# A change to a kernel

A Trainium2 kernel in raw Bass. Each change is traced through the code before it is run; then its result is given, and at the end why.

## The inputs

From the reference program:

~~~python
D_MODEL = 1024
BATCH = 1
SEQ = 256
DEPTH = 2
N_GMLP_GROUPS = 8
GMLP_GROUP_DIM = 64
GMLP_WIDTH = N_GMLP_GROUPS * GMLP_GROUP_DIM
CHUNK = 128
N_SB_HEADS = 8
SB_HEAD_DIM = 64
SB_WIDTH = N_SB_HEADS * SB_HEAD_DIM
SB_BLOCK = 128
EVEN_IN_WIDTH = 2 * GMLP_WIDTH + 3 * SB_WIDTH
EVEN_MIX_WIDTH = GMLP_WIDTH + SB_WIDTH
CONV_WIDTH = D_MODEL
CONV_K = 3
N_GROUPS = 4
EXPERTS_PER_GROUP = 8
N_EXPERTS = N_GROUPS * EXPERTS_PER_GROUP
EXPERT_TOP_K = 2
EXPERT_FF = 512
EPS = 1e-6
N_EVEN = (DEPTH + 1) // 2
N_ODD = DEPTH // 2
kernel_name = "hybrid_gmlp_stickbreak_shortconv_hmoe"
_drawn_inputs = setup_inputs
def setup_inputs(seed: int = 0) -> dict:
    key = jax.random.key(seed)
    ks = jax.random.split(key, 18)
    f32 = jnp.float32
    nrm = lambda k, shape, scale: jax.random.normal(k, shape, f32) * scale
    return {
        "x": jax.random.normal(ks[0], (BATCH, SEQ, D_MODEL), f32),
        "even_w_in": nrm(ks[1], (N_EVEN, D_MODEL, EVEN_IN_WIDTH), D_MODEL ** -0.5),
        "even_w_out": nrm(ks[2], (N_EVEN, EVEN_MIX_WIDTH, D_MODEL), EVEN_MIX_WIDTH ** -0.5),
        "gmlp_w_s": nrm(ks[3], (N_EVEN, N_GMLP_GROUPS, CHUNK, CHUNK), CHUNK ** -0.5),
        "gmlp_b_s": 1.0 + nrm(ks[4], (N_EVEN, N_GMLP_GROUPS, CHUNK), 0.1),
        "gmlp_v_gain": 1.0 + nrm(ks[5], (N_EVEN, N_GMLP_GROUPS, GMLP_GROUP_DIM), 0.05),
        "odd_w_in": nrm(ks[6], (N_ODD, D_MODEL, 3 * CONV_WIDTH), D_MODEL ** -0.5),
        "odd_conv_w": nrm(ks[7], (N_ODD, CONV_K, CONV_WIDTH), CONV_K ** -0.5),
        "odd_w_out": nrm(ks[8], (N_ODD, CONV_WIDTH, D_MODEL), CONV_WIDTH ** -0.5),
        "norm_mix": 1.0 + nrm(ks[9], (DEPTH, D_MODEL), 0.05),
        "norm_ffn": 1.0 + nrm(ks[10], (DEPTH, D_MODEL), 0.05),
        "router_group": nrm(ks[11], (DEPTH, D_MODEL, N_GROUPS), D_MODEL ** -0.5),
        "router_expert": nrm(ks[12], (DEPTH, N_GROUPS, D_MODEL, EXPERTS_PER_GROUP), D_MODEL ** -0.5),
        "w_gate": nrm(ks[13], (DEPTH, N_EXPERTS, D_MODEL, EXPERT_FF), D_MODEL ** -0.5),
        "w_up": nrm(ks[14], (DEPTH, N_EXPERTS, D_MODEL, EXPERT_FF), D_MODEL ** -0.5),
        "w_down": nrm(ks[15], (DEPTH, N_EXPERTS, EXPERT_FF, D_MODEL), EXPERT_FF ** -0.5),
        "norm_final": 1.0 + nrm(ks[16], (D_MODEL,), 0.05),
    }
def setup_inputs(seed=0):
    import zlib
    import numpy as np
    out = dict(_drawn_inputs(seed))
    spreads = {}
    factors = {}
    for name, (base, spread) in spreads.items():
        noise = np.random.default_rng([zlib.crc32(name.encode()), seed]).standard_normal(out[name].shape)
        drawn = base * np.exp(spread * noise) if base else spread * noise
        out[name] = __import__('jax').numpy.asarray(drawn.astype(out[name].dtype))
    for name, factor in factors.items():
        out[name] = (out[name] * factor).astype(out[name].dtype)
    return out
~~~

## The kernel

This version passes the check below. Parts that the changes do not touch are left out, as marked.

~~~python
# ... lines 1 to 4 stand in the diff
I32 = mybir.dt.int32
ALU = mybir.AluOpType
ACT = mybir.ActivationFunctionType
AX_X = mybir.AxisListType.X
P = 128
D = 1024
S = 256
TT = S // P
K = D // P
HD = 64
NH = 8
W1 = NH * HD
G = 4
# ... lines 18 to 25 stand in the diff
LINEAR = 40.0
RING = 9
SLOT = 4096
TRI = 3
# ... lines 30 to 38 stand in the diff
L_GAIN = L_MOE[1] + 3 * NE
def trunk(nc, x_in, even_w_in, even_w_out, gmlp_w_s, gmlp_b_s, gmlp_v_gain, odd_w_in, odd_conv_w,
          odd_w_out, norm_mix, norm_ffn, router_group, router_expert, w_gate, w_up, w_down,
          norm_final, out):
    with ExitStack() as ctx:
        def sb(name, cols, dt=F32, rows=P):
            return ctx.enter_context(nc.sbuf_tensor(name, [rows, cols], dt))
        def sem(name):
            return ctx.enter_context(nc.semaphore(name))
        ring = sb("ring", RING * SLOT)
        x = sb("x", TT * D)[:, :].rearrange("p (t d) -> p t d", t=TT)
        hn_flat = sb("hn", TT * D)
        hn = hn_flat[:, :].rearrange("p (t k q) -> p t k q", t=TT, k=K)
# ... lines 52 to 57 left out
        xb = scr[:, :]
# ... lines 59 to 64 left out
        ws = m[:, 2048:3072].rearrange("p (g s) -> p g s", g=NH)
        bs = m[:, 3072:3584].rearrange("p (j t) -> p j t", j=4)
        cbuf = m[:, 0:1024].rearrange("p (j t) -> p j t", j=4)
# ... lines 68 to 87 stand in the diff
        eq = temp(TT * NE).rearrange("p (t e) -> p t e", t=TT)
        oh1 = temp(TT * NE).rearrange("p (t e) -> p t e", t=TT)
        oh2 = temp(TT * NE).rearrange("p (t e) -> p t e", t=TT)
        chosen = temp(TT * NE).rearrange("p (t e) -> p t e", t=TT)
# ... lines 92 to 101 stand in the diff
        rows = sb("rows", P, rows=28)
        colsT = sb("colsT", 28)
        rgraw = sb("rgraw", 2 * K * G)[:, :].rearrange("p (l k g) -> p l k g", l=2, k=K)
        reraw = sb("reraw", 2 * K * NE)[:, :].rearrange("p (l g k e) -> p l g k e", l=2, g=G, k=K)
        rw = sb("rw", 2 * K * (G + NE))[:, :].rearrange("p (l k e) -> p l k e", l=2, k=K)
        ssq = sb("ssq", TT)
        rstd = sb("rstd", TT)
        ssv = sb("ssv", TT * NH)
# ... lines 110 to 118 stand in the diff
        x_loaded = [sem(f"x_loaded{t}") for t in range(TT)]
        smalls_loaded = [sem(f"smalls_loaded{i}") for i in range(7)]
# ... lines 121 to 126 stand in the diff
        std_ready, rstd_ready = sem("std_ready"), sem("rstd_ready")
        hn_dve, hn_act = sem("hn_dve"), sem("hn_act")
        turned, hT_dve, hT_act = sem("turned"), sem("hT_dve"), sem("hT_act")
        q_ready, q_taken = sem("q_ready"), sem("q_taken")
        k_ready, k_taken = sem("k_ready"), sem("k_taken")
        vv_ready, vv_taken = sem("vv_ready"), sem("vv_taken")
        v_ready, v_gelu = sem("v_ready"), sem("v_gelu")
        u_ready, u_gelu = sem("u_ready"), sem("u_gelu")
        ssv_ready, stdv_ready, vn_ready = sem("ssv_ready"), sem("stdv_ready"), sem("vn_ready")
        z_ready, clip_ready, ln_ready, sp_ready = sem("z_ready"), sem("clip_ready"), sem("ln_ready"), sem("sp_ready")
        s_ready, low_ready, a_ready = sem("s_ready"), sem("low_ready"), sem("a_ready")
        av_ready, av_taken = sem("av_ready"), sem("av_taken")
        ws_turned, ws_ready = sem("ws_turned"), sem("ws_ready")
        gate_ready, gate_taken = sem("gate_ready"), sem("gate_taken")
        o_ready = sem("o_ready")
        pc_ready, pc_taken = sem("pc_ready"), sem("pc_taken")
        ph_ready, y_made = sem("ph_ready"), sem("y_made")
        pb_ready, zc_ready = sem("pb_ready"), sem("zc_ready")
        logits_ready, exps_ready, exp2_ready, d_ready = sem("logits_ready"), sem("exps_ready"), sem("exp2_ready"), sem("d_ready")
        gsub_ready, chosen_ready, rank_ready, extra_ready = sem("gsub_ready"), sem("chosen_ready"), sem("rank_ready"), sem("extra_ready")
        sel_ready, gathered, xg_ready = sem("sel_ready"), sem("gathered"), sem("xg_ready")
        wsel_ready, cmb_turned, cmb_ready = sem("wsel_ready"), sem("cmb_turned"), sem("cmb_ready")
# ... lines 149 to 155 stand in the diff
            return ring[:, (n % RING) * SLOT:(n % RING + 1) * SLOT]
        def wide(n):
            return slot(n).rearrange("p (k f) -> p k f", k=K)
        def tall(n):
# ... lines 160 to 165 stand in the diff
            return e + ((NE + 1) * l + 2)
        def after_chunk(l, T, q):
            return T * CHUNKS + (CHUNKS * TRIS * l + q + 1)
        @block.sync
        def _(sp):
            def used_up(n):
                for l in range(2):
                    if L_MOE[l] <= n < L_MOE[l] + 3 * NE:
                        e, mat = divmod(n - L_MOE[l], 3)
                        return (gate_used, gu_ready, y_ready)[mat], after(l, e)
                if n < L_MOE[0]:
# ... lines 177 to 183 stand in the diff
                if n >= RING:
                    sp.wait_ge(*used_up(n - RING))
                load(n, src, dst)
            def cols(w, c):
# ... lines 188 to 190 left out
            def expert(l, b, i):
                e = b * TRI + i
                for mat, (w, used) in enumerate(((w_gate, gate_used), (w_up, gu_ready), (w_down, y_ready))):
                    n = L_MOE[l] + 3 * i + mat
                    src = w[l, e].rearrange("(j p) d -> p j d", p=P) if mat == 2 else \
                        w[l, e].rearrange("(p k) f -> p k f", k=K)
                    dst = tall(n) if mat == 2 else wide(n)
                    if isinstance(b, int):
                        fill(n + b * RING, src, dst)
                    else:
                        sp.wait_ge(used, after(l, e - TRI))
                        load(n, src, dst)
            def experts(l):
                for i in range(TRI):
                    expert(l, 0, i)
                with sp.Fori(1, TURNS) as b:
                    for i in range(TRI):
                        expert(l, b, i)
                for i in range(REST):
# ... lines 210 to 231 stand in the diff
            for n, c in enumerate((2, 4, 0, 3, 5, 1)):
                fill(L_ODD + n, cols(odd_w_in[0], c), wide(L_ODD + n))
            for r in range(2):
                fill(L_ODD + 6 + r, outrows(odd_w_out[0], r), tall(L_ODD + 6 + r))
            experts(1)
            fill(L_GAIN, norm_final.partition_broadcast(P), slot(L_GAIN)[:, 0:D])
            for t in range(TT):
                sp.wait_ge(final_ready, t + 1)
                sp.dma_start(out[0, t * P:(t + 1) * P, :], fin[:, t, :]).then_inc(out_stored, 16)
            sp.wait_ge(out_stored, 16 * TT)
        @block.gpsimd
        def _(pool):
            steps = [0]
            def link(ins):
                steps[0] += 1
                ins.then_inc(pool_step, 1)
                pool.wait_ge(pool_step, steps[0])
# ... lines 249 to 258 left out
            pool.memset(diag[:, :], 0.0)
            link(pool.memset(cw[:, :], 0.0))
            ramp(ident, 0, -1, 1, ALU.not_equal, 1.0)
            ramp(below, 0, 1, -1, ALU.is_gt, 0.0)
# ... lines 263 to 280 stand in the diff
            def link(ins):
# ... lines 282 to 296 stand in the diff
                    if n == 0:
                        act.wait_ge(x_loaded[t], 16)
                    else:
                        act.wait_ge(x_ready, TT * (n - 1) + t + 1)
# ... lines 301 to 304 left out
                act.activation(ssq[:, :], ssq[:, :], ACT.Sqrt, bias=eps[:, 0:1], scale=1.0 / D).then_inc(std_ready, 1)
            def norm(n):
                squares(n)
                act.wait_ge(rstd_ready, n + 1)
                act.activation(hn[:, 1].rearrange("p k q -> p q k"), x[:, 1, :].rearrange("p (q k) -> p q k", k=K),
                               ACT.Copy, scale=rstd[:, 1:2]).then_inc(hn_act, 1)
                if n == 0:
                    act.wait_ge(smalls_loaded[0], 16)
                    act.wait_ge(smalls_loaded[1], 16)
                for j in (1, 3):
                    act.wait_ge(turned, 4 * n + j + 1)
# ... lines 316 to 320 left out
            def even():
# ... lines 322 to 334 left out
                def weights(h0):
                    for h in range(h0, h0 + 4):
# ... lines 337 to 339 left out
                        act.activation(att[h % 4][:, P:2 * P], bank[h % 4][:, P:2 * P], ACT.Exp).then_inc(a_ready, 1)
                logs(0)
                weights(0)
                for t in range(TT):
                    act.wait_ge(v_ready, t + 1)
                    act.activation(v[:, t, :], bank[6 + t][:, :], ACT.Gelu).then_inc(v_gelu, 1)
# ... lines 346 to 349 left out
                for a in range(2):
                    src = gmlp_b_s[0].rearrange("(j a) t -> a j t", a=2)[a]
                    act.dma_start(bs[64 * a:64 * a + 64], src.partition_broadcast(HD)).then_inc(bs_loaded, 16)
# ... lines 353 to 358 left out
            def odd():
                for s in range(2):
                    if s:
                        act.wait_ge(y_made, 2)
                    for j in range(2):
                        act.wait_ge(pc_ready, 2 * s + j + 1)
                        act.activation(cbuf[:, 2 * j:2 * j + 2, :], bank[j][:, :].rearrange("p (j t) -> p j t", j=2),
# ... lines 366 to 378 stand in the diff
                act.wait_ge(d_ready, l + 1)
                act.activation(e2, e2, ACT.Exp).then_inc(exp2_ready, 1)
                with act.Fori(0, TURNS) as b:
                    for i in range(TRI):
                        expert(l, b * TRI + i)
                for i in range(REST):
# ... lines 385 to 404 stand in the diff
            moe(0)
            norm(2)
            odd()
# ... lines 408 to 411 left out
        def _(dve):
            steps = [0]
            def link(ins):
                steps[0] += 1
                ins.then_inc(dve_step, 1)
# ... lines 417 to 427 stand in the diff
                dve.wait_ge(rstd_ready, n + 1)
            def norm(n):
                if n:
                    update(n)
                inverse(n)
                dve.tensor_scalar(hn[:, 0].rearrange("p k q -> p q k"), x[:, 0, :].rearrange("p (q k) -> p q k", k=K),
                                  rstd[:, 0:1], None, ALU.mult).then_inc(hn_dve, 1)
                if n == 0:
                    dve.wait_ge(smalls_loaded[0], 16)
                    dve.wait_ge(smalls_loaded[1], 16)
                for j in (0, 2):
                    dve.wait_ge(turned, 4 * n + j + 1)
                    dve.tensor_tensor(hT[:, 2 * j:2 * j + 2, :], bank[4 + j][:, :].rearrange("p (k t) -> p k t", k=2),
                                      gains[:, n, 2 * j:2 * j + 2].unsqueeze(2).to_broadcast([P, 2, S]),
                                      ALU.mult).then_inc(hT_dve, 1)
            def even():
                dve.wait_ge(cols_turned, 1)
                dve.tensor_copy(colsT[:, :], bank[0][:, 0:28]).then_inc(cols_ready, 1)
                for j in range(2):
                    dve.wait_ge(k_ready, j + 1)
                    dve.tensor_copy(kT[:, 2 * j:2 * j + 2, :],
                                    bank[6 + j][:, :].rearrange("p (j t) -> p j t", j=2)).then_inc(k_taken, 1)
# ... lines 450 to 507 left out
            def odd():
                link(dve.memset(ybuf[:, :, 0:PAD], 0.0))
                for s in range(2):
# ... lines 511 to 516 left out
                    for tap in range(CONV):
                        for j in range(4):
                            w = colsT[:, tap * K + 4 * s + j:tap * K + 4 * s + j + 1]
                            src = ybuf[:, j, tap:tap + S]
# ... lines 521 to 531 left out
            def pick(dst, logits, top, scores, best, n):
                link(dve.tensor_reduce(top, logits, AX_X, ALU.max))
                link(dve.tensor_tensor(scores, logits, top.unsqueeze(2).to_broadcast([P, TT, n]), ALU.is_equal))
                ranks = rank32[:, 0:n].unsqueeze(1).to_broadcast([P, TT, n])
# ... lines 536 to 538 left out
            def route(l):
# ... lines 540 to 544 left out
                dve.sem_inc(gsub_ready, 1)
# ... lines 546 to 553 left out
                dve.tensor_tensor(e2, m2, m1, ALU.subtract).then_inc(d_ready, 1)
                dve.tensor_tensor(chosen, oh1, oh2, ALU.add).then_inc(chosen_ready, 1)
# ... lines 556 to 565 left out
                pos3 = pos[:, :].rearrange("p (t e) -> p t e", t=TT)[:, :, 0:NE]
                link(dve.tensor_tensor(cw3, oh1, oh2, ALU.add))
                dve.wait_ge(rank_ready, l + 1)
                link(dve.scalar_tensor_tensor(out=ml, in0=bank[5][:, 0:TT * NE].rearrange("p (t e) -> p t e", t=TT),
# ... lines 570 to 580 stand in the diff
            def select(l, T):
# ... lines 582 to 595 stand in the diff
                    dve.wait_ge(gathered, after_chunk(l, T, q))
                    b = (BA, BB)[q % 2]
                    dve.tensor_tensor(xg[:, KC * q:KC * (q + 1), :],
                                      b[:, 0:KC * TRI * CAP].rearrange("p (k c) -> p k c", k=KC),
                                      gains[:, 2 * l + 1, KC * q:KC * (q + 1)].unsqueeze(2).to_broadcast([P, KC, TRI * CAP]),
                                      ALU.mult).then_inc(xg_ready, 1)
            def expert(l, T, i, last_turn=False, last=False):
                e = T * TRI + i
                if i == 0 and not last_turn:
# ... lines 605 to 611 stand in the diff
                    dve.wait_ge(cmb_turned, after(l, e))
                    weigh(l, e + 1)
            def moe(l):
                dve.memset(cmb, 0.0).then_inc(cmb_ready, 1)
                dve.memset(yy, 0.0).then_inc(yy_ready, 1)
# ... lines 617 to 621 left out
                with dve.Fori(0, TURNS) as b:
                    for i in range(TRI):
                        expert(l, b, i)
# ... lines 625 to 656 stand in the diff
            norm(0)
            even()
            norm(1)
# ... lines 660 to 667 left out
            for t in range(TT):
                dve.scalar_tensor_tensor(out=fin[:, t, :], in0=x[:, t, :], scalar=rstd[:, t:t + 1],
                                         in1=slot(L_GAIN)[:, 0:D], op0=ALU.mult, op1=ALU.mult).then_inc(final_ready, 1)
        @block.tensor
        def _(pe):
            def norm(n):
                pe.wait_ge(hn_dve, n + 1)
                pe.wait_ge(hn_act, n + 1)
                for j in range(4):
# ... lines 677 to 680 left out
                    last.then_inc(turned, 1)
# ... lines 682 to 714 left out
            def even():
# ... lines 716 to 718 left out
                def scores(h):
# ... lines 720 to 722 left out
                    pe.matmul(b[:, S:S + P], kT[r, c, P:S], qT[r, c, P:S], start=False, stop=False,
                              skip_group_check=True).then_inc(z_ready, 1)
                def suffixes(h):
# ... lines 726 to 729 left out
                    pe.matmul(b[:, S:S + P], nlin[:, :], a[:, S:S + P], start=False, stop=True,
                              skip_group_check=True).then_inc(s_ready, 1)
                def values(h0, b):
                    for h in range(h0, h0 + 4):
# ... lines 734 to 738 left out
                        last = pe.matmul(o[:, P:S], vv[:, 1, w], a[:, S:S + P], start=False, stop=True,
                                         skip_group_check=True)
# ... lines 741 to 777 left out
            def odd():
# ... lines 779 to 786 left out
                    if s:
                        pe.wait_ge(zc_ready, 2)
                    channels(L + 3 * s + 2, (4, 5), pb_ready)
# ... lines 790 to 824 stand in the diff
                    if q >= 2:
                        pe.wait_ge(xg_ready, after_chunk(l, T, q - 2))
                    b = (BA, BB)[q % 2]
# ... lines 828 to 831 left out
                    last.then_inc(gathered, 1)
            def expert(l, T, i):
                e = T * TRI + i
# ... lines 835 to 841 stand in the diff
                scatter()
                pe.wait_ge(wsel_ready, after(l, e))
                turn_wsel().then_inc(cmb_turned, 1)
# ... lines 845 to 859 stand in the diff
                                         rw[:, l, k, :], start=k == 0, stop=k == K - 1)
                last.then_inc(logits_ready, 1)
                pe.wait_ge(cmb_ready, after_z(l, -1))
                pe.wait_ge(yy_ready, after_z(l, -1))
# ... lines 864 to 873 left out
                pe.wait_ge(xg_ready, after_chunk(l, 0, CHUNKS - 1))
                with pe.Fori(0, TURNS) as T:
                    for i in range(TRI):
                        expert(l, T, i)
                for i in range(REST):
                    expert(l, TURNS, i)
# ... lines 880 to 914 stand in the diff
            pe.transpose(bank[0][:, 0:28], rows[:, :], ident[0:28, 0:28]).then_inc(cols_turned, 1)
            norm(0)
# ... lines 917 to 940 left out
~~~

## The check

Each version is built for the chip and then run in the instruction-level simulator with its race detector on. The run must end, and the outputs must be finite and agree with the reference within bounds. A version can fail by a data race, a semaphore race, a deadlock, NaN or inf, wrong values, a read of memory that it has not written, or a refusal by the build. The simulator fills memory that was never written with NaN and refuses most reads of bytes that still belong to an earlier tile.

## Change 1, to the kernel above

~~~diff
--- before.py
+++ after.py
@@ -1,4 +1,4 @@
-from contextlib import ExitStack
+from contextlib import ExitStack, contextmanager
 import concourse.bass as bass
 from concourse import mybir
 F32 = mybir.dt.float32
@@ -18,8 +18,10 @@
 EG = 8
 NE = G * EG
 FF = 512
-FH = FF // 2
-CAP = 64
+CAP = 32
+NP = P // CAP
+FP = FF // NP
+DP = D // NP
 CONV = 3
 EPS = 1e-6
 BIG = 1e30
@@ -30,9 +32,10 @@
 TURNS = (NE - 1) // TRI
 REST = NE - TURNS * TRI
 TRIS = TURNS + 1
-CHUNKS = 4
+CHUNKS = 2
 KC = K // CHUNKS
-MAX_EXTRA = (S - 1) // CAP
+MAX_MORE = (S - 1) // CAP
+MAX_TOTAL = 2 * S // CAP
 L_EVEN = 0
 L_MOE = [7, 7 + 3 * NE + 8]
 L_ODD = 7 + 3 * NE
@@ -68,20 +71,20 @@
         PAD = CONV - 1
         ybuf = m[:, 1024:1024 + 4 * (S + PAD)].rearrange("p (j t) -> p j t", j=4)
         cv = m[:, 2080:3104].rearrange("p (j t) -> p j t", j=4)
-        xg = m[:, 0:1536].rearrange("p (k c) -> p k c", k=K)
-        sel = m[:, 1536:1920].rearrange("p (t c) -> p t c", t=TT)
-        wsel = m[:, 1920:2176].rearrange("p (t c) -> p t c", t=TT)
-        cmb = m[:, 2176:2432]
-        sg = m[:, 2432:2688]
-        hh = m[:, 2688:2944]
-        hhT = m[:, 2944:3200].rearrange("p (c s) -> p c s", c=2)
-        yy = m[:, 3200:3712]
-        tmp_at = [3712]
+        used_m = [0]
         def temp(cols):
-            at = tmp_at[0]
-            tmp_at[0] += cols
-            assert tmp_at[0] <= 5120
+            at = used_m[0]
+            used_m[0] += cols
+            assert used_m[0] <= 5120
             return m[:, at:at + cols]
+        xg = temp(K * TRI * CAP).rearrange("p (k c) -> p k c", k=K)
+        sel = temp(TT * TRI * CAP).rearrange("p (t c) -> p t c", t=TT)
+        wsel = temp(TT * P).rearrange("p (t c) -> p t c", t=TT)
+        cmb = temp(TT * P)
+        sg = temp(FP)
+        hh = temp(FP)
+        hhT = temp(P)
+        yy = temp(DP)
         lg = temp(TT * (G + NE)).rearrange("p (t e) -> p t e", t=TT)
         ml = temp(TT * NE).rearrange("p (t e) -> p t e", t=TT)
         ml2 = temp(TT * NE).rearrange("p (t e) -> p t e", t=TT)
@@ -92,10 +95,13 @@
         gs = temp(TT * G).rearrange("p (t g) -> p t g", t=TT)
         geq = temp(TT * G).rearrange("p (t g) -> p t g", t=TT)
         (gmax, gsum, gidx, m1, m2, i1, e2, den, wt1, wt2) = (temp(TT) for _ in range(10))
-        cnt = temp(NE)
-        over = temp(MAX_EXTRA + 2)
-        ident, below, upto, nlin, ones, nones, diag, slots = (sb(n, P) for n in (
-            "ident", "below", "upto", "nlin", "ones", "nones", "diag", "slots"))
+        over = temp(NE * MAX_MORE).rearrange("p (e r) -> p e r", e=NE)
+        more = temp(NE)
+        HALO = NE // 2
+        sums = [temp(HALO + NE) for _ in range(2)]
+        ident, below, upto, nlin, ones, nones, diag = (sb(n, P) for n in (
+            "ident", "below", "upto", "nlin", "ones", "nones", "diag"))
+        count = sb("count", S)
         rank32 = sb("rank32", NE)
         eps = sb("eps", 1)
         gains = sb("gains", 4 * K)[:, :].rearrange("p (n k) -> p n k", n=4)
@@ -110,9 +116,9 @@
         rsv = sb("rsv", TT * NH)
         pos = sb("pos", TT * (NE + 1))
         cw = sb("cw", TT * (NE + 1))
-        posx = sb("posx", TT * (NE + 1))
-        extra = sb("extra", 1, I32)
-        bank = [ctx.enter_context(nc.psum_tensor(f"bank{i}", [P, 512], F32)) for i in range(8)]
+        extra = sb("extra", 2 * NE + 1, I32)
+        psum = ctx.enter_context(nc.psum_tensor("psum", [P, 8, 512], F32))
+        bank = [psum[:, i, :] for i in range(8)]
         GU, YB, BA, BB = bank[4], bank[5], bank[6], bank[7]
         landed = [sem(f"landed{i}") for i in range(RING)]
         gate_used, out_half = sem("gate_used"), sem("out_half")
@@ -121,6 +127,7 @@
         final_ready = sem("final_ready")
         ws_loaded, bs_loaded, out_stored = sem("ws_loaded"), sem("bs_loaded"), sem("out_stored")
         pool_step, consts_ready = sem("pool_step"), sem("consts_ready")
+        router_ready = sem("router_ready")
         dve_step, act_step = sem("dve_step"), sem("act_step")
         cols_turned, cols_ready = sem("cols_turned"), sem("cols_ready")
         x_ready = sem("x_ready")
@@ -149,7 +156,7 @@
         gu_ready, silu_ready, h_ready = sem("gu_ready"), sem("silu_ready"), sem("h_ready")
         h_turned, hhT_ready, y_ready, yy_ready = sem("h_turned"), sem("hhT_ready"), sem("y_ready"), sem("yy_ready")
         xs = [{n: sem(f"x{n}{l}") for n in (
-            "landed", "gate", "pos", "sel", "gathered", "xg", "gu", "silu", "h", "turned", "evac", "y", "yy", "done")}
+            "landed", "gate", "sel", "gathered", "xg", "gu", "silu", "h", "turned", "evac", "y", "yy", "done")}
             for l in range(2)]
         block = ctx.enter_context(nc.Block())
         def slot(n):
@@ -160,6 +167,22 @@
             return slot(n).rearrange("p (j d) -> p j d", j=4)
         def wait_landed(eng, n, turns=0):
             eng.wait_ge(landed[n % RING], (turns + (n // RING + 1)) * 16)
+        @contextmanager
+        def further(eng):
+            total = eng.value_load(extra[0:1, 2 * NE:2 * NE + 1], min_val=0, max_val=MAX_TOTAL)
+            @contextmanager
+            def each():
+                with eng.Fori(0, NE) as e:
+                    blocks = eng.value_load(extra[0:1, bass.ds(e, 1)], min_val=0, max_val=MAX_MORE)
+                    before = eng.value_load(extra[0:1, bass.ds(e + NE, 1)], min_val=0, max_val=MAX_TOTAL)
+                    with eng.If(blocks > 0):
+                        with eng.Fori(0, blocks) as r:
+                            yield e, r, before + r + 1
+                    eng.nop()
+            each.total = total
+            with eng.If(total > 0):
+                yield each
+            eng.nop()
         def after(l, e):
             return e + (NE * l + 1)
         def after_z(l, e):
@@ -177,7 +200,7 @@
                     return ((q_ready, 2), (k_ready, 2), (vv_ready, 2), (v_ready, 2), (u_ready, 2),
                             (out_half, 1), (o_ready, TT))[n - L_EVEN]
                 return ((pc_ready, 2), (ph_ready, 2), (pb_ready, 2), (pc_ready, 4), (ph_ready, 4), (pb_ready, 4),
-                        (out_half, 2), (o_ready, 3 * TT))[n - L_ODD]
+                        (out_half, 2), (o_ready, 2 * TT + 1))[n - L_ODD]
             def load(n, src, dst):
                 sp.dma_start(dst, src).then_inc(landed[n % RING], 16)
             def fill(n, src, dst):
@@ -210,22 +233,31 @@
                     expert(l, TURNS, i)
                 X = xs[l]
                 sp.wait_ge(extra_ready, l + 1)
-                blocks = sp.value_load(extra[0:1, 0:1], min_val=0, max_val=MAX_EXTRA)
-                with sp.If(blocks > 0):
-                    with sp.Fori(0, blocks) as r:
-                        with sp.Fori(0, NE) as e:
-                            for mat, w in enumerate((w_gate, w_up, w_down)):
-                                sp.wait_ge(X[("done", "gate", "gu")[mat]], r * NE + e + 1)
-                                if mat < 2:
-                                    src = w[l, e].rearrange("(p k) f -> p k f", k=K)
-                                    dst = xb.rearrange("p (k f) -> p k f", k=K)
-                                else:
-                                    src = w[l, e].rearrange("(j p) d -> p j d", p=P)
-                                    dst = xb.rearrange("p (j d) -> p j d", j=4)
-                                sp.dma_start(dst, src).then_inc(X["landed"], 16)
-                sp.nop()
+                with further(sp) as each:
+                    with each() as (e, r, n):
+                        for mat, w in enumerate((w_gate, w_up, w_down)):
+                            sp.wait_ge(X[("done", "gate", "gu")[mat]], n)
+                            if mat < 2:
+                                src = w[l, e].rearrange("(p k) f -> p k f", k=K)
+                                dst = xb.rearrange("p (k f) -> p k f", k=K)
+                            else:
+                                src = w[l, e].rearrange("(j p) d -> p j d", p=P)
+                                dst = xb.rearrange("p (j d) -> p j d", j=4)
+                            sp.dma_start(dst, src).then_inc(X["landed"], 16)
+            def small_loads():
+                sp.dma_start(rows[0:24, :], odd_conv_w[0].rearrange("c (j p) -> (c j) p", p=P)).then_inc(smalls_loaded[2], 16)
+                sp.dma_start(rows[24:28, :], gmlp_v_gain[0].rearrange("(j a) d -> j (a d)", a=2)).then_inc(smalls_loaded[3], 16)
+                for l in range(2):
+                    sp.dma_start(rgraw[:, l], router_group[l].rearrange("(p k) g -> p k g", k=K)).then_inc(smalls_loaded[5], 16)
+                    sp.dma_start(reraw[:, l], router_expert[l].rearrange("g (p k) e -> p g k e", k=K)).then_inc(smalls_loaded[6], 16)
+            for t in range(TT):
+                sp.dma_start(x[:, t, :], x_in[0, t * P:(t + 1) * P, :]).then_inc(x_loaded[t], 16)
+            sp.dma_start(gains[:, 0:4:2, :], norm_mix.rearrange("n (p k) -> p n k", k=K)).then_inc(smalls_loaded[0], 16)
+            sp.dma_start(gains[:, 1:4:2, :], norm_ffn.rearrange("n (p k) -> p n k", k=K)).then_inc(smalls_loaded[1], 16)
             for n, c in enumerate((2, 3, 4, 1, 0)):
                 fill(L_EVEN + n, cols(even_w_in[0], c), wide(L_EVEN + n))
+                if n == 0:
+                    small_loads()
             for r in range(2):
                 fill(L_EVEN + 5 + r, outrows(even_w_out[0], r), tall(L_EVEN + 5 + r))
             experts(0)
@@ -263,18 +295,18 @@
             ramp(upto, 0, 1, -1, ALU.is_ge, 0.0)
             ramp(diag, 0, 1, -1, ALU.is_gt, -BIG)
             ramp(nlin, 0, -1, 1, ALU.is_ge, 0.0)
-            pool.iota(slots[:, :].rearrange("p (h c) -> p h c", h=2), [[0, 2], [1, CAP]], base=0,
-                      channel_multiplier=0, allow_small_or_imprecise_dtypes=True)
+            pool.iota(count[:, :], [[1, S]], base=0, channel_multiplier=0, allow_small_or_imprecise_dtypes=True)
+            pool.memset(pos[:, :], -1.0)
             link(pool.iota(rank32[:, :], [[-1, NE]], base=NE, channel_multiplier=0,
                            allow_small_or_imprecise_dtypes=True))
+            pool.sem_inc(consts_ready, 1)
             for i in (5, 6):
                 pool.wait_ge(smalls_loaded[i], 32)
             for l in range(2):
                 pool.tensor_copy(rw[:, l, :, 0:G], rgraw[:, l])
                 for g in range(G):
                     last = pool.tensor_copy(rw[:, l, :, G + EG * g:G + EG * (g + 1)], reraw[:, l, g])
-            link(last)
-            pool.memset(pos[:, :], -1.0).then_inc(consts_ready, 1)
+            last.then_inc(router_ready, 1)
         @block.scalar
         def _(act):
             steps = [0]
@@ -282,15 +314,6 @@
                 steps[0] += 1
                 ins.then_inc(act_step, 1)
                 act.wait_ge(act_step, steps[0])
-            for t in range(TT):
-                act.dma_start(x[:, t, :], x_in[0, t * P:(t + 1) * P, :]).then_inc(x_loaded[t], 16)
-            act.dma_start(gains[:, 0:4:2, :], norm_mix.rearrange("n (p k) -> p n k", k=K)).then_inc(smalls_loaded[0], 16)
-            act.dma_start(gains[:, 1:4:2, :], norm_ffn.rearrange("n (p k) -> p n k", k=K)).then_inc(smalls_loaded[1], 16)
-            act.dma_start(rows[0:24, :], odd_conv_w[0].rearrange("c (j p) -> (c j) p", p=P)).then_inc(smalls_loaded[2], 16)
-            act.dma_start(rows[24:28, :], gmlp_v_gain[0].rearrange("(j a) d -> j (a d)", a=2)).then_inc(smalls_loaded[3], 16)
-            for l in range(2):
-                act.dma_start(rgraw[:, l], router_group[l].rearrange("(p k) g -> p k g", k=K)).then_inc(smalls_loaded[5], 16)
-                act.dma_start(reraw[:, l], router_expert[l].rearrange("g (p k) e -> p g k e", k=K)).then_inc(smalls_loaded[6], 16)
             act.wait_ge(consts_ready, 1)
             def squares(n):
                 for t in range(TT):
@@ -366,13 +389,13 @@
                                        ACT.Copy).then_inc(pc_taken, 1)
             def expert(l, e):
                 act.wait_ge(gu_ready, after(l, e))
-                act.activation(sg, GU[:, 0:FH], ACT.Silu).then_inc(silu_ready, 1)
+                act.activation(sg, GU[:, 0:FP], ACT.Silu).then_inc(silu_ready, 1)
                 act.wait_ge(cmb_turned, after(l, e))
                 act.activation(cmb, BB[:, 0:S], ACT.Copy).then_inc(cmb_ready, 1)
                 act.wait_ge(h_turned, after(l, e))
-                act.activation(hhT, BA[:, 0:FH].rearrange("p (c s) -> p c s", c=2), ACT.Copy).then_inc(hhT_ready, 1)
+                act.activation(hhT, BA[:, 0:P], ACT.Copy).then_inc(hhT_ready, 1)
                 act.wait_ge(y_ready, after(l, e))
-                act.activation(yy, YB[:, :], ACT.Copy).then_inc(yy_ready, 1)
+                act.activation(yy, YB[:, 0:DP], ACT.Copy).then_inc(yy_ready, 1)
             def moe(l):
                 act.wait_ge(gsub_ready, l + 1)
                 act.activation(gs, gs, ACT.Exp).then_inc(exps_ready, 1)
@@ -385,20 +408,15 @@
                     expert(l, TURNS * TRI + i)
                 X = xs[l]
                 act.wait_ge(extra_ready, l + 1)
-                blocks = act.value_load(extra[0:1, 0:1], min_val=0, max_val=MAX_EXTRA)
-                with act.If(blocks > 0):
-                    with act.Fori(0, blocks) as r:
-                        with act.Fori(0, NE) as e:
-                            n = r * NE + e + 1
-                            act.wait_ge(X["gu"], n)
-                            act.activation(sg, GU[:, 0:FH], ACT.Silu).then_inc(X["silu"], 1)
-                            act.wait_ge(X["turned"], n)
-                            act.activation(cmb, BB[:, 0:S], ACT.Copy)
-                            act.activation(hhT, BA[:, 0:FH].rearrange("p (c s) -> p c s", c=2),
-                                           ACT.Copy).then_inc(X["evac"], 1)
-                            act.wait_ge(X["y"], n)
-                            act.activation(yy, YB[:, :], ACT.Copy).then_inc(X["yy"], 1)
-                act.nop()
+                with further(act) as each:
+                    with each() as (e, r, n):
+                        act.wait_ge(X["gu"], n)
+                        act.activation(sg, GU[:, 0:FP], ACT.Silu).then_inc(X["silu"], 1)
+                        act.wait_ge(X["turned"], n)
+                        act.activation(cmb, BB[:, 0:S], ACT.Copy)
+                        act.activation(hhT, BA[:, 0:P], ACT.Copy).then_inc(X["evac"], 1)
+                        act.wait_ge(X["y"], n)
+                        act.activation(yy, YB[:, 0:DP], ACT.Copy).then_inc(X["yy"], 1)
             norm(0)
             even()
             norm(1)
@@ -417,11 +435,10 @@
                 dve.wait_ge(dve_step, steps[0])
             def update(n):
                 for t in range(TT):
-                    dve.wait_ge(o_ready, TT * (n - 1) + t + 1)
-                    for c in range(2):
-                        xc = x[:, t, 512 * c:512 * (c + 1)]
-                        last = dve.tensor_tensor(xc, bank[2 * t + c][:, :], xc, ALU.add)
-                    last.then_inc(x_ready, 1)
+                    dve.wait_ge(o_ready, (TT + 1) * ((n - 1) // 2) + (t + 1 if n % 2 else TT + 1))
+                    src = psum[:, 2 * t:2 * t + 2, :] if n % 2 else psum[:, 0:NP, DP * t:DP * (t + 1)]
+                    xt = x[:, t, :].rearrange("p (c d) -> p c d", c=2 if n % 2 else NP)
+                    dve.tensor_tensor(xt, src, xt, ALU.add).then_inc(x_ready, 1)
             def inverse(n):
                 dve.wait_ge(std_ready, n + 1)
                 dve.reciprocal(rstd[:, :], ssq[:, :]).then_inc(rstd_ready, 1)
@@ -570,11 +587,23 @@
                                               scalar=1.0, in1=chosen, op0=ALU.add, op1=ALU.mult))
                 link(dve.tensor_scalar(pos3, ml, -1.0, None, ALU.add))
             def more_blocks(l):
-                link(dve.tensor_reduce(cnt[:, 0:1], bank[5][:, TT * NE:TT * NE + NE], AX_X, ALU.max))
-                for r in range(MAX_EXTRA):
-                    link(dve.tensor_scalar(over[:, r:r + 1], cnt[:, 0:1], float(CAP * (r + 1)), None, ALU.is_gt))
-                link(dve.tensor_reduce(over[:, MAX_EXTRA:MAX_EXTRA + 1], over[:, 0:MAX_EXTRA], AX_X, ALU.add))
-                link(dve.tensor_copy(extra[:, :], over[:, MAX_EXTRA:MAX_EXTRA + 1]))
+                limits = count[:, CAP:CAP * MAX_MORE + 1:CAP]
+                counts = bank[5][:, TT * NE:TT * NE + NE]
+                link(dve.tensor_tensor(over, counts.unsqueeze(2).to_broadcast([P, NE, MAX_MORE]),
+                                       limits.unsqueeze(1).to_broadcast([P, NE, MAX_MORE]), ALU.is_gt))
+                link(dve.tensor_reduce(more, over, AX_X, ALU.add))
+                for buf in sums:
+                    link(dve.memset(buf, 0.0))
+                link(dve.tensor_copy(sums[0][:, HALO:], more))
+                step, n = 1, 0
+                while step < NE:
+                    src, dst = sums[n % 2], sums[(n + 1) % 2]
+                    link(dve.tensor_tensor(dst[:, HALO:], src[:, HALO:], src[:, HALO - step:HALO - step + NE], ALU.add))
+                    step, n = 2 * step, n + 1
+                total = sums[n % 2]
+                link(dve.tensor_copy(extra[:, 0:NE], more))
+                link(dve.tensor_tensor(extra[:, NE:2 * NE], total[:, HALO:], more, ALU.subtract))
+                link(dve.tensor_copy(extra[:, 2 * NE:], total[:, HALO + NE - 1:]))
                 dve.sem_inc(extra_ready, 1)
             def at(e, t):
                 return (e + t * (NE + 1))
@@ -582,14 +611,15 @@
                 for i in range(TRI):
                     for t in range(TT):
                         c = at(T * TRI + i, t)
-                        last = dve.tensor_scalar(sel[:, t, CAP * i:CAP * (i + 1)], slots[:, 0:CAP],
+                        last = dve.tensor_scalar(sel[:, t, CAP * i:CAP * (i + 1)], count[:, 0:CAP],
                                                  pos[:, bass.ds(c, 1)], None, ALU.is_equal)
                 last.then_inc(sel_ready, 1)
             def weigh(l, e):
                 for t in range(TT):
                     c = at(e, t)
-                    last = dve.tensor_scalar(wsel[:, t, :], slots[:, :], pos[:, bass.ds(c, 1)], cw[:, bass.ds(c, 1)],
-                                             ALU.is_equal, ALU.mult)
+                    last = dve.tensor_scalar(wsel[:, t, :].rearrange("p (n c) -> p n c", n=NP),
+                                             count[:, 0:CAP].unsqueeze(1).to_broadcast([P, NP, CAP]),
+                                             pos[:, bass.ds(c, 1)], cw[:, bass.ds(c, 1)], ALU.is_equal, ALU.mult)
                 last.then_inc(wsel_ready, 1)
             def gather(l, T):
                 for q in range(CHUNKS):
@@ -605,7 +635,7 @@
                     select(l, T + 1)
                 dve.wait_ge(gu_ready, after(l, e))
                 dve.wait_ge(silu_ready, after(l, e))
-                dve.tensor_tensor(hh, GU[:, FH:2 * FH], sg, ALU.mult).then_inc(h_ready, 1)
+                dve.tensor_tensor(hh, GU[:, FP:2 * FP], sg, ALU.mult).then_inc(h_ready, 1)
                 if i == TRI - 1:
                     gather(l, T + 1)
                 if not last:
@@ -625,32 +655,26 @@
                 for i in range(REST):
                     expert(l, TURNS, i, last_turn=True, last=i == REST - 1)
                 X = xs[l]
-                link(dve.tensor_copy(posx[:, :], pos[:, :]))
-                blocks = dve.value_load(extra[0:1, 0:1], min_val=0, max_val=MAX_EXTRA)
-                with dve.If(blocks > 0):
-                    with dve.Fori(0, blocks) as r:
-                        dve.tensor_scalar(posx[:, :], posx[:, :], float(-CAP), None, ALU.add).then_inc(X["pos"], 1)
-                        with dve.Fori(0, NE) as e:
-                            n = r * NE + e + 1
-                            dve.wait_ge(X["pos"], r + 1)
-                            dve.wait_ge(X["done"], n)
-                            for t in range(TT):
-                                c = at(e, t)
-                                dve.tensor_scalar(sel[:, t, 0:CAP], slots[:, 0:CAP], posx[:, bass.ds(c, 1)], None,
-                                                  ALU.is_equal)
-                                last = dve.tensor_scalar(wsel[:, t, :], slots[:, :], posx[:, bass.ds(c, 1)],
-                                                         cw[:, bass.ds(c, 1)], ALU.is_equal, ALU.mult)
-                            last.then_inc(X["sel"], 1)
-                            dve.wait_ge(X["gathered"], n)
-                            dve.tensor_tensor(xg[:, :, 0:CAP], BA[:, :].rearrange("p (k c) -> p k c", k=K),
-                                              gains[:, 2 * l + 1, :].unsqueeze(2).to_broadcast([P, K, CAP]),
-                                              ALU.mult).then_inc(X["xg"], 1)
-                            dve.wait_ge(X["gu"], n)
-                            dve.wait_ge(X["silu"], n)
-                            dve.tensor_tensor(hh, GU[:, FH:2 * FH], sg, ALU.mult).then_inc(X["h"], 1)
-                    dve.wait_ge(X["done"], blocks * NE + 1)
-                    dve.tensor_copy(posx[:, :], pos[:, :])
-                dve.nop()
+                with further(dve) as each:
+                    with each() as (e, r, n):
+                        dve.wait_ge(X["done"], n)
+                        for t in range(TT):
+                            c = at(e, t)
+                            ranks = count[:, bass.ds((r + 1) * CAP, CAP)]
+                            dve.tensor_scalar(sel[:, t, 0:CAP], ranks, pos[:, bass.ds(c, 1)], None, ALU.is_equal)
+                            last = dve.tensor_scalar(wsel[:, t, :].rearrange("p (n c) -> p n c", n=NP),
+                                                     ranks.unsqueeze(1).to_broadcast([P, NP, CAP]),
+                                                     pos[:, bass.ds(c, 1)], cw[:, bass.ds(c, 1)], ALU.is_equal, ALU.mult)
+                        last.then_inc(X["sel"], 1)
+                        dve.wait_ge(X["gathered"], n)
+                        dve.tensor_tensor(xg[:, :, 0:CAP], BA[:, 0:K * CAP].rearrange("p (k c) -> p k c", k=K),
+                                          gains[:, 2 * l + 1, :].unsqueeze(2).to_broadcast([P, K, CAP]),
+                                          ALU.mult).then_inc(X["xg"], 1)
+                        dve.wait_ge(X["gu"], n)
+                        dve.wait_ge(X["silu"], n)
+                        dve.tensor_tensor(hh, GU[:, FP:2 * FP], sg, ALU.mult).then_inc(X["h"], 1)
+                    dve.wait_ge(X["done"], each.total + 1)
+                    dve.tensor_copy(more[:, 0:1], more[:, 0:1])
             dve.wait_ge(consts_ready, 1)
             for t in range(TT):
                 dve.wait_ge(x_loaded[t], 16)
@@ -790,35 +814,31 @@
                 pe.wait_ge(y_made, 4)
                 pe.wait_ge(zc_ready, 2)
                 project_out(L + 6, lambda: pe.wait_ge(zc_ready, 4))
-            def gate_up(rhs, half_of, b, lo):
+            def gate_up(w, block_of, lo):
                 for k in range(K):
-                    for half in range(2):
-                        last = pe.matmul(b[CAP * half:CAP * (half + 1), lo:lo + FH], half_of(k),
-                                         rhs[:, k, FH * half:FH * (half + 1)], start=k == 0, stop=k == K - 1)
+                    for part in range(NP):
+                        last = pe.matmul(GU[CAP * part:CAP * (part + 1), lo:lo + FP], block_of(k),
+                                         w[:, k, FP * part:FP * (part + 1)], start=k == 0, stop=k == K - 1)
                 return last
-            def down(rhs):
-                for f in range(4):
-                    for half in range(2):
-                        last = pe.matmul(YB[CAP * half:CAP * (half + 1), :], hhT[:, f % 2, CAP * (f // 2):CAP * (f // 2 + 1)],
-                                         rhs[:, f, 512 * half:512 * (half + 1)], start=f == 0, stop=f == 3)
+            def down(w):
+                for f in range(NP):
+                    for part in range(NP):
+                        last = pe.matmul(YB[CAP * part:CAP * (part + 1), 0:DP], hhT[:, CAP * f:CAP * (f + 1)],
+                                         w[:, f, DP * part:DP * (part + 1)], start=f == 0, stop=f == NP - 1)
                 return last
-            def scatter(start=False, signal=None):
-                for t in range(TT):
-                    for half in range(2):
-                        r = slice(CAP * half, CAP * (half + 1))
-                        last = pe.matmul(bank[2 * t + half][:, :], cmb[r, P * t:P * (t + 1)], yy[r, :],
-                                         start=start, stop=False, skip_group_check=True)
-                    if signal is not None:
-                        last.then_inc(signal, 1)
+            def scatter(start=False):
+                for t in range(TT):
+                    for part in range(NP):
+                        r = slice(CAP * part, CAP * (part + 1))
+                        last = pe.matmul(bank[part][:, DP * t:DP * (t + 1)], cmb[r, P * t:P * (t + 1)], yy[r, :],
+                                         start=start and t == 0, stop=False, skip_group_check=True)
                 return last
             def turn_wsel():
                 for t in range(TT):
                     last = pe.transpose(BB[:, P * t:P * (t + 1)], wsel[:, t, :], ident[:, :])
                 return last
             def turn_h():
-                for c in range(2):
-                    last = pe.transpose(BA[:, P * c:P * (c + 1)], hh[:, P * c:P * (c + 1)], ident[:, :])
-                return last
+                return pe.transpose(BA[:, 0:P], hh, ident[:, :])
             def gather(l, T):
                 pe.wait_ge(sel_ready, T + (TRIS * l + 1))
                 for q in range(CHUNKS):
@@ -835,7 +855,7 @@
                 n = L_MOE[l] + 3 * i
                 for mat in range(2):
                     wait_landed(pe, n + mat, T)
-                    last = gate_up(wide(n + mat), lambda k: xg[:, k, CAP * i:CAP * (i + 1)], GU, FH * mat)
+                    last = gate_up(wide(n + mat), lambda k: xg[:, k, CAP * i:CAP * (i + 1)], FP * mat)
                     last.then_inc((gate_used, gu_ready)[mat], 1)
                 pe.wait_ge(yy_ready, after_z(l, e - 1))
                 pe.wait_ge(cmb_ready, after_z(l, e - 1))
@@ -845,15 +865,16 @@
                 if i == TRI - 1:
                     pe.wait_ge(cmb_ready, after_z(l, e))
                     gather(l, T + 1)
-                    pe.wait_ge(xg_ready, after_chunk(l, T + 1, 2))
+                    pe.wait_ge(xg_ready, after_chunk(l, T + 1, 0))
                 pe.wait_ge(h_ready, after(l, e))
                 turn_h().then_inc(h_turned, 1)
                 pe.wait_ge(hhT_ready, after(l, e))
                 wait_landed(pe, n + 2, T)
                 down(tall(n + 2)).then_inc(y_ready, 1)
                 if i == TRI - 1:
-                    pe.wait_ge(xg_ready, after_chunk(l, T + 1, 3))
+                    pe.wait_ge(xg_ready, after_chunk(l, T + 1, CHUNKS - 1))
             def moe(l):
+                pe.wait_ge(router_ready, 1)
                 for t in range(TT):
                     for k in range(K):
                         last = pe.matmul(bank[4][:, (G + NE) * t:(G + NE) * (t + 1)], hT[:, k, P * t:P * (t + 1)],
@@ -880,35 +901,30 @@
                 pe.wait_ge(yy_ready, after_z(l, NE - 1))
                 pe.wait_ge(cmb_ready, after_z(l, NE - 1))
                 X = xs[l]
-                scatter(signal=o_ready)
+                scatter().then_inc(o_ready, 1)
                 pe.wait_ge(extra_ready, l + 1)
-                blocks = pe.value_load(extra[0:1, 0:1], min_val=0, max_val=MAX_EXTRA)
-                with pe.If(blocks > 0):
+                with further(pe) as each:
                     xw, xt = xb.rearrange("p (k f) -> p k f", k=K), xb.rearrange("p (j d) -> p j d", j=4)
                     pe.sem_inc(X["done"], 1)
-                    with pe.Fori(0, blocks) as r:
-                        with pe.Fori(0, NE) as e:
-                            n = r * NE + e + 1
-                            pe.wait_ge(X["sel"], n)
-                            for k in range(K):
-                                for t in range(TT):
-                                    last = pe.matmul(BA[:, CAP * k:CAP * (k + 1)], hn[:, t, k, :], sel[:, t, 0:CAP],
-                                                     start=t == 0, stop=t == TT - 1)
-                            last.then_inc(X["gathered"], 1)
-                            pe.wait_ge(X["xg"], n)
-                            for mat in range(2):
-                                pe.wait_ge(X["landed"], (r * NE + e) * 48 + 16 * (mat + 1))
-                                last = gate_up(xw, lambda k: xg[:, k, 0:CAP], GU, FH * mat)
-                                last.then_inc(X[("gate", "gu")[mat]], 1)
-                            turn_wsel()
-                            pe.wait_ge(X["h"], n)
-                            turn_h().then_inc(X["turned"], 1)
-                            pe.wait_ge(X["evac"], n)
-                            pe.wait_ge(X["landed"], n * 48)
-                            down(xt).then_inc(X["y"], 1)
-                            pe.wait_ge(X["yy"], n)
-                            scatter().then_inc(X["done"], 1)
-                pe.nop()
+                    with each() as (e, r, n):
+                        pe.wait_ge(X["sel"], n)
+                        for k in range(K):
+                            for t in range(TT):
+                                last = pe.matmul(BA[:, CAP * k:CAP * (k + 1)], hn[:, t, k, :], sel[:, t, 0:CAP],
+                                                 start=t == 0, stop=t == TT - 1)
+                        last.then_inc(X["gathered"], 1)
+                        pe.wait_ge(X["xg"], n)
+                        for mat in range(2):
+                            pe.wait_ge(X["landed"], n * 48 - 16 * (2 - mat))
+                            gate_up(xw, lambda k: xg[:, k, 0:CAP], FP * mat).then_inc(X[("gate", "gu")[mat]], 1)
+                        turn_wsel()
+                        pe.wait_ge(X["h"], n)
+                        turn_h().then_inc(X["turned"], 1)
+                        pe.wait_ge(X["evac"], n)
+                        pe.wait_ge(X["landed"], n * 48)
+                        down(xt).then_inc(X["y"], 1)
+                        pe.wait_ge(X["yy"], n)
+                        scatter().then_inc(X["done"], 1)
             pe.wait_ge(consts_ready, 1)
             pe.wait_ge(smalls_loaded[2], 16)
             pe.wait_ge(smalls_loaded[3], 16)
~~~

### Trace

1. Hunks in order.
 - Imports gain `contextmanager`.
 - `CAP` 64→32, `NP`=4, `FP`=128, `DP`=256; `CHUNKS` 4→2, so `KC`=4; `MAX_MORE`=7, `MAX_TOTAL`=16.
 - All of the router and expert scratch in `m` is relaid by `temp`; `more`, `sums` are new.
 - `slots` becomes `count` (256 columns), `posx` goes, `extra` grows to 65 int32 columns, and the eight banks become slices of one `psum` tensor.
 - `router_ready` is added; the X semaphore "pos" goes.
 - `further` replaces the (r, e) overflow loops on SP, ACT, DVE and PE.
 - The `o_ready` count changes in `used_up` and `update`.
 - Input DMAs move from ACT to SP; Pool signals `consts_ready` earlier.
 - `more_blocks`, `select`, `weigh`, `gate_up`, `down`, `scatter` and `turn_h` are rewritten.

2. Does the SBUF still fit? Printed columns: ring 36864, x 2048, hn 2048, `m` 5120, and `xb` needs 4096. Seven constants take 896, `count` 256, rank32 32, eps 1, gains 32, rows 128, colsT 28, rgraw 64, reraw 512, rw 576, ssq/rstd/ssv/rsv 36, pos and cw 132, extra 65. The sum is 52934 columns, 211736 bytes; the Trainium skill's SBUF page gives about 208 KiB (212992) usable. Net growth over the passing version is 126 columns, 504 bytes. Some allocations are left out, so the total is not exact, but the printed sum fits.

3. `m` scratch: xg 768, sel 192, wsel 256, cmb 256, sg, hh and hhT 128 each, yy 256 come to 2112. The visible remainder is under 1200 columns, far below 5120. Does the new placement collide with cbuf 0:1024, ybuf 1024:2056 or cv 2080:3104? `moe(l)` starts after a norm whose `update` waits for the output projection. The odd mixer starts after `update(2)`, which waits `o_ready` 3 and follows `X["done"]`. Every PE read of cmb, yy, wsel and xg precedes those increments, and ACT's writes precede the PE reads. Ordered both ways.

4. Pool: `memset(pos)` and `iota(count)` carry no link, then `link(iota(rank32))`, then `sem_inc(consts_ready)`. Can the signal precede pos? Each Q7 core works its own 16 partitions in instruction order, so rank32's completion over all cores implies the earlier two are complete. The sequencer increment sits after that wait. The `rw` copies now end in `router_ready`, and PE waits `router_ready` before the logits matmul, the only printed reader.

5. Moved DMAs: x, gains, rows, rgraw and reraw keep their semaphores. Pool waits 32 on indices 5 and 6, the sum of two DMAs each, so partial counts cannot satisfy it. SP meets no wait before `small_loads`, as `fill` waits only for n ≥ 9. No cycle.

6. `o_ready`: even gives 2, moe 1, odd 2, moe 1. `update(1)` waits 1, 2; `update(2)` waits 3·0+3=3; `update(3)` waits 4, 5; `update(4)` waits 6. `used_up` asks 2·2+1=5 for the odd out weights, the value after the odd projection. Consistent.

7. Expert math. `gate_up` writes GU partitions 32·part with columns lo:lo+128, for FF columns 128·part onward. Column tiles begin at 0, 32, 64, 96. The up group's `start` clears bits of the finished gate group, not its data. `turn_h` gives BA[f, 32·part+c]; `hhT[:, 32f:32f+32]` is therefore FF block f, matching `w[:, f]` in the `(j p)` layout. `down` puts y[c, 256·part+d] at YB quadrant part. Its four groups are open together but in separate quadrants, and the PSUM page treats those as independent.

8. `scatter` contracts 32 rows at partition 32·part into `bank[part]`, columns 256·t. Is a bank shared by two row tiles? Bank 0 sees only part 0, bank 3 only part 3: no. With `start and t == 0`, the first matmul clears the whole 2 KiB bank over all quadrants, so t=1 meets clear bits and overwrites. The later `update` reads `psum[:, 0:4, 256t:256t+256]` as (c d), c=4: column 256·part+d, correct. One VectorE input is PSUM, and multi-bank reads are allowed.

9. Gather banks: 4·96=384 columns fit in 512. With two chunks the `q >= 2` wait never fires. Is BA or BB overwritten early? At i=2, PE has waited `cmb_ready` for e (BB evacuated) and `hhT_ready` for e−1 (BA read). It then waits chunk 0 before `turn_h` on BA and chunk 1 before the next `turn_wsel` on BB. `after_chunk` with T=10, l=0, q=1 gives 22; l=1, T=0, q=0 gives 23. Contiguous. DVE forms h before waiting for `gathered`, and PE emits both chunks unconditionally, so no cycle forms.

10. `more_blocks`: limits are 32, 64, …, 224, seven values. Every step is linked. Prefix steps 1, 2, 4, 8, 16 read from 16−step, all inside the 48 columns with a zero halo in both buffers. After five passes the result is `sums[1]`; subtracting `more` gives the exclusive sum, and the last column the total. The bank 5 read precedes DVE's first h, which PE needs before writing YB, provided the left-out call stands before the loop.

11. `further`: first block n=1, last n=total. PE starts `done` at 1 and block n raises it to n+1; DVE finally waits total+1. `landed` for n=1 is 16, 32, 48; for n=2, 64, 80, 96. SP issues up after `gate` n and down after `gu` n, so one load is in flight. For r=6, `count` starts at 224 and ends at 256, inside the tensor. The two context managers each yield exactly once, at build time. All four engines read the same counts, so they agree on trips.

12. Is `extra` rewritten for layer 1 while another engine still reads layer 0's? SP loads odd weights only after its loop, ACT and PE feed norm(2) only after theirs, and DVE's next write comes after those results. Ordered. The old `posx` decrement and its "pos" signal vanish together; `pos` is only read now, so nothing needs that wait.

13. `wsel` is rewritten in the overflow path after `done` n; its earlier PE read is covered by the `cmb_ready` wait before the scatter. `hh` is read by `turn_h` before `done` as well. Last, `more[:, 0:1]` copied onto itself touches DVE-only data.

14. No fault survives. The riskiest access is the shared-bank scatter with a single `start`; `start=start and t == 0`, with one bank per row tile, closes it. The residual risk is the partly printed SBUF sum and dynamic slices in the builder. The forecast is a pass.

Verdict before the run: it passes the check (chance of passing: 79 in 100).

### Result

The version passed the check.

## Why change 1 passed

A near version failed with a data race:

~~~text
PsumBankConflict: PSUM bank conflict (core 0): DVE READ(psum) and the earlier PE WRITE(psum) both use PSUM bank 0, partitions 0-31, and nothing orders them: the earlier instruction is PE instruction #3395 and engine DVE is only synchronized with PE instructions through #3394.
Prior Instruction I-2714 :  PE Matmult out=[dt.float32@psum_set+256:[[4096, 128], [1, 256]]] in=[dt.float32@m_set+1856:[[5120, 32], [1, 256]], dt.float32@m_set+1344:[[5120, 32], [1, 128]]] start_tensor_calc=False stop_tensor_calc=False tile_size=(32, 128) tile_position=(0, 0) 
[cut]
~~~

From that version to this one:

~~~diff
--- before.py
+++ after.py
@@ -201,5 +201,5 @@
                             (out_half, 1), (o_ready, TT))[n - L_EVEN]
                 return ((pc_ready, 2), (ph_ready, 2), (pb_ready, 2), (pc_ready, 4), (ph_ready, 4), (pb_ready, 4),
-                        (out_half, 2), (o_ready, 3 * TT))[n - L_ODD]
+                        (out_half, 2), (o_ready, 2 * TT + 1))[n - L_ODD]
             def load(n, src, dst):
                 sp.dma_start(dst, src).then_inc(landed[n % RING], 16)
@@ -436,5 +436,5 @@
             def update(n):
                 for t in range(TT):
-                    dve.wait_ge(o_ready, TT * (n - 1) + t + 1)
+                    dve.wait_ge(o_ready, (TT + 1) * ((n - 1) // 2) + (t + 1 if n % 2 else TT + 1))
                     src = psum[:, 2 * t:2 * t + 2, :] if n % 2 else psum[:, 0:NP, DP * t:DP * (t + 1)]
                     xt = x[:, t, :].rearrange("p (c d) -> p c d", c=2 if n % 2 else NP)
@@ -827,5 +827,5 @@
                                          w[:, f, DP * part:DP * (part + 1)], start=f == 0, stop=f == NP - 1)
                 return last
-            def scatter(start=False, signal=None):
+            def scatter(start=False):
                 for t in range(TT):
                     for part in range(NP):
@@ -833,6 +833,4 @@
                         last = pe.matmul(bank[part][:, DP * t:DP * (t + 1)], cmb[r, P * t:P * (t + 1)], yy[r, :],
                                          start=start and t == 0, stop=False, skip_group_check=True)
-                    if signal is not None:
-                        last.then_inc(signal, 1)
                 return last
             def turn_wsel():
@@ -904,5 +902,5 @@
                 pe.wait_ge(cmb_ready, after_z(l, NE - 1))
                 X = xs[l]
-                scatter(signal=o_ready)
+                scatter().then_inc(o_ready, 1)
                 pe.wait_ge(extra_ready, l + 1)
                 with further(pe) as each:
~~~

The easiest break was the handover of the expert sums from PE to DVE. The old `scatter` wrote `bank[2 * t + half]`, so token tile t owned two banks and a signal per t was safe: `update` read only those two. The change puts both tiles in all four banks, `bank[part][:, DP * t:DP * (t + 1)]`, and an even `update` reads `psum[:, 0:NP, DP * t:DP * (t + 1)]`.

The near version still signalled after each t. Its DVE could read bank 0 for tile 0 while PE wrote `psum_set+256`, which is bank 0, columns 256 on: tile 1, part 0. The operands agree: `m_set+1344` is cmb column 128, `m_set+1856` is yy. DVE was synchronized only through PE #3394, one short of #3395. Disjoint columns do not help: the message names bank 0, partitions 0-31, and the Trainium skill's PSUM page says a collision goes by bank and quadrant.

Here `scatter().then_inc(o_ready, 1)` signals once, after the last matmul of both tiles, and even updates wait for `TT + 1` within each triple: 3 and 6. The overflow scatters are held by `dve.wait_ge(X["done"], each.total + 1)`.

On a chip. No chip run of this version is shown, and a pass in the simulator leaves that open.

The trace in hindsight. The forecast was right, but the decisive risk was only half examined. Step 6 recounted the `o_ready` values correctly (1, 2; 3; 4, 5; 6; and 5 for the odd out weights). It never asked why one signal must now cover both tiles. Step 8 found the new column layout and the four-bank read, yet tested only row tiles and `start` bits, and step 14 ranked that first.



Step 2's fit and step 10's place for the `more_blocks` call rested on left-out lines; the pass settles both for the build and the simulator. It also settles step 14's doubt about dynamic slices in the builder.

To carry over. When accumulators are repacked so that tiles which had their own PSUM banks now share them, check that the reader waits for the last write to any column of each bank it reads, not just to its own columns.
